# A change to a kernel

A Trainium2 kernel in raw Bass. Each change is traced through the code before it is run; then its result is given, and at the end why.

## The inputs

From the reference program:

~~~python
D_MODEL = 1024
BATCH = 1
SEQ = 512
DEPTH = 1
N_HEADS = 8
HEAD_DIM = D_MODEL // (2 * N_HEADS)
V_DIM = 2 * HEAD_DIM
ATT_QK_WIDTH = N_HEADS * 2 * HEAD_DIM
ATT_V_WIDTH = N_HEADS * V_DIM
ROPE_DIM = HEAD_DIM // 4
ROPE_THETA = 500000.0
Q_BLOCK = 128
POOL_WINDOWS = (2, 4, 8, 16)
N_POOL_GROUPS = 4
POOL_GROUP_IN = 128
POOL_WIDTH = N_POOL_GROUPS * POOL_GROUP_IN
POOL_GROUP_OUT = D_MODEL // N_POOL_GROUPS
N_BRANCHES = 2
D_FF = 4 * D_MODEL
IN_WIDTH = 2 * ATT_QK_WIDTH + ATT_V_WIDTH + POOL_WIDTH + N_BRANCHES * D_MODEL
RMS_EPS = 1e-6
SB_HEADS = 8
SB_HEAD_DIM = 64
SB_WIDTH = SB_HEADS * SB_HEAD_DIM
CONV_WIDTH = D_MODEL // 2
CONV_K = 3
MEM_LEN = 256
MEM_HEADS = 4
MEM_HEAD_DIM = D_MODEL // MEM_HEADS
FFN_HIDDEN = -(-8 * D_MODEL // (3 * 256)) * 256
EPS = 1e-6
IN_SPLITS = (SB_WIDTH, SB_WIDTH, SB_WIDTH, CONV_WIDTH, CONV_WIDTH, CONV_WIDTH, D_MODEL, D_MODEL)
IN_WIDTH_2 = sum(IN_SPLITS)
_drawn_inputs = setup_inputs
def setup_inputs(seed=0):
    out = dict(first_inputs(seed))
    for name, value in second_inputs(seed + 1).items():
        if name != "x":
            out[name + "_2"] = value
    return out
def setup_inputs(seed=0):
    import zlib
    import numpy as np
    out = dict(_drawn_inputs(seed))
    spreads = {}
    factors = {'lam_k1': 3.373,
     'lam_q2': 3.578,
     'subln_g': 5.017,
     'norm_mem_q_2': 8.0,
     'norm_mem_kv_2': 7.405,
     'norm_ffn_2': 8.0}
    for name, (base, spread) in spreads.items():
        noise = np.random.default_rng([zlib.crc32(name.encode()), seed]).standard_normal(out[name].shape)
        drawn = base * np.exp(spread * noise) if base else spread * noise
        out[name] = __import__('jax').numpy.asarray(drawn.astype(out[name].dtype))
    for name, factor in factors.items():
        out[name] = (out[name] * factor).astype(out[name].dtype)
    return out
~~~

## The kernel

This version passes the check below. Parts that the changes do not touch are left out, as marked.

~~~python
import math
from contextlib import ExitStack
import numpy as np
import concourse.bass as bass
from concourse import mybir
F32 = mybir.dt.float32
F32R = mybir.dt.float32r
I32 = mybir.dt.int32
ALU = mybir.AluOpType
ACT = mybir.ActivationFunctionType
AX = mybir.AxisListType.X
P = 128
S = 512
D = 1024
EPS = 1e-6
HEAD = 64
# ... lines 17 to 34 left out
ROT = slice(48, 80)
NRAW, NW = 3, 3
ON_POOL = ()
TABLES = {ACT.Exp: ("exp_and_others", "natural_log_exp_and_others"), ACT.Tanh: ("exp_and_others",),
          ACT.Ln: ("natural_log_exp_and_others",), ACT.Sigmoid: ("sigmoid_and_others",), ACT.Sin: ("trig_and_small",),
# ... lines 40 to 43 left out
HEADS_A = [(NAMES_A[word[0]], int(word[1])) for word in ORDER_A.split()]
FIRST_A, WAIT_A, PACE_A, BACKLOG = 6, 2, 7 / 3, 6
SPARE = -1
FREED_BY = {2: 0, 3: 1, 4: 2, 5: 3, 7: 4}
GROUPS = ((0, 1), (2,), (3,))
# ... lines 49 to 55 stand in the diff
CLOSING_A = (("pv_a", 6), ("sq_a", 7), ("sq_lo", 8), ("ss_a", 9), ("rs_a", 10), ("op_a", 11))
CLOSING_LAST = (("pv_a", 6), ("sq_a", 7), ("ss_a", 8), ("rs_a", 9), ("op_a", 10))
WARM = 11
HALVED = 4
def plan():
    u = [("va0", 0, 512), ("va", (0, 0), 512)]
    u += [("va", (h, kp), 1024) for h in range(2) for kp in range(4) if (h, kp) != (0, 0)]
    for kind, i in HEADS_A:
# ... lines 64 to 70 left out
    u += [("vb", (0, kp), 1024) for kp in range(4)]
# ... lines 72 to 79 left out
    u += [("vm", (0, kp), 1024) for kp in range(4)]
    u += [("qm", n, 1024) for n in range(8)]
    u += [("vm", (1, kp), 1024) for kp in range(4)]
# ... lines 83 to 88 left out
class Order:
# ... lines 90 to 92 left out
        self.clock, self.jobs = 0, {}
# ... lines 94 to 117 left out
    def later(self, n, *step, first=False):
        at = self.jobs.setdefault(self.clock + n, [])
        at.insert(0 if first else len(at), step)
# ... lines 121 to 190 left out
    def build(self):
# ... lines 192 to 213 left out
        for k in range(9):
            at = between.setdefault((1 + k // 4, k % 4), [])
# ... lines 216 to 261 left out
        for n, (kind, i) in enumerate(HEADS_A):
# ... lines 263 to 309 left out
    def close_a(self):
# ... lines 311 to 324 left out
        for n in range(8):
            step = ("residual", "wo", n)
            if n < 3:
                self.put("part", self.unit_of[step], self.turn_of.get(step, SPARE), 6, 8)
# ... lines 329 to 344 left out
    def mlp(self):
# ... lines 346 to 352 left out
            self.down(q)
            for f in range(16 + 8 * q, 24 + 8 * q):
                self.up(f)
                self.put("up", f)
# ... lines 357 to 369 stand in the diff
        between = {(0, 3): [("norm2",)]}
        for k in range(9):
            at = between.setdefault((1 + k // 4, k % 4), [])
            if k < 8:
                at.append(("xn_mul", k))
            if k > 0:
                at.append(("xn_lo", k - 1))
        between[2, 3].append(("cols", "mix"))
        self.v_gemm("vb", 0, 4, between)
        for m in range(4):
            self.later((1, 1, 3, 3)[m], "vev", "vb", 0, m)
        self.later(4, "norm2b")
        for k in range(8):
            self.later(8 + 3 * k, "scale_x", k)
        self.put("mask_b")
        evac = {"qb": ("qk_b", 0), "kb": ("qk_b", 1), "ub": ("conv_u",), "gc": ("conv_g",), "gb": ("conv_y",)}
        for name, p in PAIRS_B:
            step = (evac[name][0], p, *evac[name][1:])
            self.gemm(name, p, step)
            self.later(0, *step)
            if (name, p) == ("kb", 0):
                self.attention_b(self.clock + 2)
            elif name == "gc":
                self.later(1, "taps", p)
            elif name == "gb":
                self.later(1, "conv_split", p)
        def gates(n):
            for w in range(2):
                self.gemm(("sa", "sb")[w], n, ("gate_b", n, w))
                self.later(0, "gate_b", n, w)
# ... lines 400 to 519 left out
    def tally(self, *kinds, each=1, but=()):
        n, at = 0, {}
# ... lines 522 to 526 left out
    def before(self, *kinds):
        prev, at = None, {}
# ... lines 529 to 533 left out
def program(nc, a, out):
    order = Order()
    steps, units, unit_of, turn_of, freed_by = order.steps, order.units, order.unit_of, order.turn_of, order.freed_by
    tally, before = order.tally, order.before
    unit_at = {u: n for n, u in enumerate((name, i) for name, i, _ in units)}
    ctx = ExitStack()
    with ctx:
        def sb(name, shape, dt=F32):
            return ctx.enter_context(nc.sbuf_tensor(name, shape, dt))
        def pb(name, shape):
            return ctx.enter_context(nc.psum_tensor(name, shape, F32))
        def sem(name):
            return ctx.enter_context(nc.semaphore(name))
# ... lines 547 to 550 left out
        T = sb("T", [P, 8, S])
# ... lines 552 to 556 left out
        QK = sb("QK", [P, 2, 8, S], F32R)
        QKh, QKl = QK[:, 0, :, :], QK[:, 1, :, :]
        WTh, WTl = sb("WTh", [P, 4, S], F32R), sb("WTl", [P, 4, S], F32R)
        ID = sb("ID", [P, P])
        ONE = sb("ONE", [P, P], F32R)
        MSK = sb("MSK", [P, S])
# ... lines 563 to 566 left out
        SC = pb("SC", [P, 2, S])
        TP = pb("TP", [P, 2, S])
# ... lines 569 to 589 left out
        SCm = SC[:, :, :].rearrange("p a (b m) -> p (a b) m", b=2)
        zbuf = [(MGh, MGl), (Vh, Vl)]
        merged = [(QKh, QKl, k) for k in range(4)] + [(Vh, Vl, k) for k in range(4)]
# ... lines 593 to 607 left out
        def columns_of(i):
            return slice(2 * P, 3 * P) if i == 0 else slice(0, (i + 1) * P)
        def weight_of(s, c):
            t = group_of(s)
            return T[:, (3 + t % 3, 6 + t % 2)[c], columns_of(s % 4)]
        def w_tile(v):
            name, i, c = units[v]
            if name == "f2" and i >= HALVED:
                at = slice((i - HALVED) * c, (i - HALVED + 1) * c)
                return LASTh[:, at], LASTl[:, at]
            return WH[:, v % NW, 0:c], WL[:, v % NW, 0:c]
        def gain(c, k):
# ... lines 620 to 627 stand in the diff
            return SC[:, 1, :] if name == "attn" else M[:, :]
        def cols_bank(name):
            return TP[:, 1, :] if name == "attn" else M[:, :]
        def pm(h, m):
# ... lines 632 to 645 left out
        d_gain, d_id, d_lam, d_f, d_pos, d_mask, d_cnt, d_mem, d_out = (sem(f"d_{n}") for n in (
            "gain", "id", "lam", "f", "pos", "mask", "cnt", "mem", "out"))
# ... lines 648 to 680 left out
        v_bank, v_hi, v_lo = sem("v_bank"), sem("v_hi"), sem("v_lo")
        VEV = tally("vev")
# ... lines 683 to 724 left out
        sb_done, sb_masked, sb_fail, sb_win = sem("sb_done"), sem("sb_masked"), sem("sb_fail"), sem("sb_win")
        SB = tally("scores_b", each=2)
        wb_all, wb_done = sem("wb_all"), sem("wb_done")
        WB = tally("weights_b")
        tb_done, wtb_hi, wtb_lo = sem("tb_done"), sem("wtb_hi"), sem("wtb_lo")
        TB = tally("turn_b", each=2)
# ... lines 731 to 752 left out
        block = ctx.enter_context(nc.Block())
        @block.sync
        def _(e):
            cst = a["cst"]
            for step in steps:
# ... lines 758 to 773 left out
                elif kind == "consts":
                    e.dma_start(ID[:, :], cst[:, K_ID:K_ID + P]).then_inc(d_id, 16)
# ... lines 776 to 778 left out
                    e.dma_start(MSK[:, :], cst[:, K_MA:K_MA + S]).then_inc(d_mask, 16)
# ... lines 780 to 809 left out
                        sl = slot(2 * p + j // 2, j % 2)
                        e.dma_start(QK[ROT, :, sl, :].bitcast(F32), T[32 * j:32 * j + 32, 1:3, :]).then_inc(d_rout, 16)
                elif kind == "mask_b":
                    e.wait_ge(sa_max, 2 * SA["scores_a", 7, 3])
# ... lines 814 to 820 stand in the diff
                    e.wait_ge(out_done, OUT[step])
                    e.dma_start(out[n][:, hs], X[:, n, hs]).then_inc(d_out, 16)
            e.wait_ge(d_out, 16 * 16)
        @block.tensor
        def _(e):
            def mm(dst, st, mv, start=False, stop=False):
                return e.matmul(dst, st, mv, start=start, stop=stop, skip_group_check=True)
            def moving(name, i, k):
# ... lines 829 to 832 left out
                if name == "dn":
                    hi, lo = zbuf[i // 8 % 2]
                    return hi[:, k, :], lo[:, k, :]
                if name in ("f0", "f1", "f2"):
                    hi, lo = zbuf[int(name[1]) % 2]
                    return hi[:, k, :], lo[:, k, :]
                if name == "mx":
                    hi, lo, j = merged[k]
                    return hi[:, j, :], lo[:, j, :]
# ... lines 842 to 870 left out
            def g_bank(g):
                if g < 2:
                    e.wait_ge(v_lo, VEV["vev", "va", 0, g])
# ... lines 874 to 877 left out
            def m_bank(step):
                last = M_BEFORE[step]
                if last is None:
                    e.wait_ge(v_lo, VEV["vev", "va", 0, 3])
# ... lines 882 to 885 left out
            def chunks(u, g, k0, k1):
                name, i, width = units[u]
                dst = SC[:, 0, :] if g == SPARE else G[:, g % 2, 0:MEM] if name == "km" else G[:, g % 2, :]
# ... lines 889 to 894 left out
                for k in range(k0, k1):
                    c = slice(k * P, (k + 1) * P)
                    wh, wl = WH[:, u % NW, c], WL[:, u % NW, c]
                    hi, lo = moving(name, i, k)
# ... lines 899 to 901 left out
                    mm(dst, wh, hi, start=(k == 0))
                    if first:
                        e.wait_ge(*first[1])
                    mm(dst, wh, lo)
# ... lines 906 to 908 left out
                    t = mm(dst, wl, hi, stop=last)
                    if last:
                        t.then_inc(unit_done, 1)
            v_banks = {("va", 0): (G[:, 0, :], G[:, 1, :], O[:, :], M[:, :]),
                       ("va", 1): (SC[:, 0, :], SC[:, 1, :], TP[:, 0, :], TP[:, 1, :]),
                       ("vb", 0): (SC[:, 0, :], SC[:, 1, :], TP[:, 0, :], TP[:, 1, :]),
                       ("vm", 0): (TP[:, 0, :], TP[:, 1, :]), ("vm", 1): (O[:, :], M[:, :])}
            n = SA["scores_a", 7, 3]
            v_free = {("va", 1, 0): (lam_exp, 1), ("va", 1, 1): (ms_done, NRM["norm", "attn"]),
# ... lines 918 to 924 stand in the diff
            def pv_heads(bank, weights, v_of, vcol):
                c = slice(vcol * P, (vcol + 1) * P)
                wth, wtl = weights
                for j in range(4):
                    v = v_of(j)
                    mm(bank[:, j * P:S], Vh[:, v, c], wth[:, j, j * P:S], start=(j == 0))
                    mm(bank[:, j * P:S], Vh[:, v, c], wtl[:, j, j * P:S])
                    t = mm(bank[:, j * P:S], Vl[:, v, c], wth[:, j, j * P:S], stop=(j == 3))
                return t
            for step in steps:
                kind, arg = step[0], step[1:]
                if kind == "ones":
                    e.wait_ge(ones_set, 1)
                    for _ in range(WARM):
                        e.matmul(SC[:, 0, 0:P], ONEF, ONEF, start=True, stop=True)
                elif kind == "v_first":
# ... lines 941 to 945 left out
                    for m in range(4):
                        mm(banks[m], MGh[:, 0, m * P:(m + 1) * P], wh, start=True)
                    e.wait_ge(*lo_of[u])
                    for m in range(4):
                        mm(banks[m], MGh[:, 0, m * P:(m + 1) * P], wl)
                    e.wait_ge(x_lo, 1)
                    for m in range(4):
                        t = mm(banks[m], MGl[:, 0, m * P:(m + 1) * P], wh)
                    t.then_inc(unit_done, 1)
                elif kind == "mm":
                    u, g, part = arg
                    n = units[u][2] // P
                    chunks(u, g, 4 * part, min(n, 4) if part == 0 else n)
# ... lines 959 to 983 left out
                elif kind == "vmm":
                    u, m = arg
                    name, at, width = units[u]
# ... lines 987 to 993 left out
                    for kk, k in enumerate(ks):
                        c = slice(m * P, (m + 1) * P)
                        if name == "vm":
                            hi, lo = WTmh[:, k, c], WTml[:, k, c]
                        else:
                            hi, lo = MGh[:, k, c], MGl[:, k, c]
# ... lines 1000 to 1016 left out
                elif kind == "lam":
                    e.wait_ge(lam_prod, 1)
                    e.matmul(SC[:, 0, 0:2], ONEF[0:HEAD, :], LP, start=True, stop=True).then_inc(lam_sum, 1)
                elif kind == "norm":
# ... lines 1021 to 1023 left out
                    if ("acc_hi", arg[0]) in SQH:
# ... lines 1025 to 1027 left out
                        mm(M[:, :], ONE[:, :], SQl, stop=True).then_inc(sum_done, 1)
# ... lines 1029 to 1048 left out
                elif kind == "wp":
# ... lines 1050 to 1063 left out
                    mm(M[:, :], wl, MGh[:, 7, :], stop=True).then_inc(wp_first if j == 0 else unit_done, 1)
                elif kind == "scores_a":
                    h, i = arg
                    n = (i + 1) * P
                    sq_, sk_ = slot(h, 0), slot(h, 1)
                    qs = slice(i * P, (i + 1) * P)
# ... lines 1070 to 1072 left out
                    for part in range(3):
                        for c in range(2):
                            r = slice(c * HEAD, (c + 1) * HEAD)
                            q, k = ((QKh, QKh), (QKh, QKl), (QKl, QKh))[part]
                            if part == 0 and (h, i) == (0, 0):
                                e.wait_ge(v_lo, VEV["vev", "va", 1, c])
                            elif part == 0 and i != 1:
                                e.wait_ge(sa_max, 2 * SA[step] - 3 + c)
                            t = mm(SC[:, c, columns_of(i)], q[r, sq_, qs], k[r, sk_, 0:n], start=(part == 0), stop=(part == 2))
                            if part == 2:
                                t.then_inc(sa_done, 1)
                elif kind == "turn_a":
                    h, i = arg
                    src = weight_of(4 * h + i, 0)
                    if h == 0 and i < 2:
                        e.wait_ge(v_lo, VEV["vev", "va", 1, 2 + i])
# ... lines 1089 to 1093 left out
                    for j in range(i + 1):
                        t = e.transpose(TP[:, i % 2, j * P:(j + 1) * P], src[:, j * P:(j + 1) * P], ID[:, :])
                    t.then_inc(turned, 1)
                elif kind == "pv_a":
                    h = arg[0]
                    if h in (0, 4):
                        e.wait_ge(v_lo, VEV["vev", "va", h // 4, 3])
# ... lines 1101 to 1104 left out
                elif kind == "ss_a":
                    h = arg[0]
                    m_bank(step)
                    if h < 7:
                        e.wait_ge(oq_hi, OQH["sq_a", h])
                        mm(M[:, :], ONE[:, :], MGh[:, h, :], start=True)
                        e.wait_ge(oq_lo, OQH["sq_a", h])
                        mm(M[:, :], ONE[:, :], MGl[:, h, :], stop=True).then_inc(ss_done, 1)
                    else:
# ... lines 1114 to 1149 stand in the diff
                    for c, bank in enumerate((O, M)):
                        if p > 0:
                            e.wait_ge(ob_lo, 2 * p - 1 + c)
                        elif c == 0:
                            e.wait_ge(v_lo, VEV["vev", "vb", 0, 3])
# ... lines 1155 to 1157 left out
                        e.wait_ge(wtb_lo, 8 * p + 7 + c)
                        pv_heads(bank, turned_of(c), lambda j: j, p).then_inc(pvb_done, 1)
                elif kind == "scores_m":
                    h = arg[0]
                    for m in range(4):
# ... lines 1163 to 1169 stand in the diff
                            c = 2 * h + kk
                            qs = slice(m * P, (m + 1) * P)
                            if m == 0:
                                e.wait_ge(km_hi, c + 1)
                                e.wait_ge(qm_hi, QM["qm", c])
                            mm(dst, MGh[:, c, qs], QMh[:, c, :], start=(kk == 0))
                            if m == 0:
                                e.wait_ge(g_empty, EMPTY["km", c])
                            mm(dst, MGh[:, c, qs], QMl[:, c, :])
                            if m == 0:
                                e.wait_ge(qm_lo, QM["qm", c])
                            t = mm(dst, MGl[:, c, qs], QMh[:, c, :], stop=(kk == 1))
                        t.then_inc(sm_done, 1)
                elif kind == "turn_m":
                    h = arg[0]
                    e.wait_ge(sm_done2, 4 * (h + 1))
                    for mb in range(2):
                        if h == 0:
                            e.wait_ge(v_lo, VEV["vev", "vm", 0, mb])
                        else:
                            e.wait_ge(tm_lo, 2 * (h - 1) + mb + 1)
                        for m in range(4):
                            t = e.transpose(TP[:, mb, m * P:(m + 1) * P], pm(h, m)[:, mb * P:(mb + 1) * P], ID[:, :])
                        t.then_inc(tm_done, 1)
                elif kind == "pv_m":
                    h = arg[0]
                    for dd in range(2):
# ... lines 1197 to 1202 left out
                        elif h == 2:
                            e.wait_ge(v_lo, VEV["vev", "vm", 1, dd])
                        else:
                            e.wait_ge(om_lo, 2 * (h - 1) + dd + 1)
                        for mb in range(2):
# ... lines 1208 to 1210 left out
                            e.wait_ge(v_lo, VEV["vev", "vm", col // S, mb])
# ... lines 1212 to 1217 left out
        def _(e):
# ... lines 1219 to 1223 left out
            def hi(dst, src, scale=1.0):
                return e.activation(dst, src, ACT.Copy, scale=scale)
            def root(ms, r, n):
# ... lines 1227 to 1230 left out
                e.activation(r, r, ACT.Exp, scale=-0.5).then_inc(r_exp, 1)
            x_of = {"mlp": "wo", "mq": "mx", "ffn": "om", "fin": "f2"}
            for step in steps:
# ... lines 1234 to 1314 left out
                elif kind == "lam":
                    table(ACT.Exp)
                    e.wait_ge(lam_sum, 1)
                    e.activation(LE, SC[:, 0, 0:2], ACT.Exp).then_inc(lam_exp, 1)
                elif kind == "vev":
# ... lines 1320 to 1334 left out
                    hi(Vh[:, v, :], src, 1.0 if name == "vm" else RC[:, m:m + 1]).then_inc(v_hi, 1)
# ... lines 1336 to 1340 left out
                elif kind == "sines":
# ... lines 1342 to 1345 left out
                    e.activation(SIN, A0, ACT.Sin, scale=SGN).then_inc(sin_done, 1)
                elif kind == "qk":
# ... lines 1348 to 1351 left out
                    hi(QKh[:, slot(h, w), :], G[:, turn_of[step] % 2, :], HEAD ** -0.5 if w == 0 else 1.0).then_inc(qk_hi, 1)
# ... lines 1353 to 1356 left out
                elif kind == "gate":
# ... lines 1358 to 1369 left out
                    e.activation(gate_of(h, w), G[:, turn_of[step] % 2, :], ACT.Tanh, scale=0.5).then_inc(g_moved, 1)
# ... lines 1371 to 1433 left out
                elif kind == "rs_a":
# ... lines 1435 to 1443 left out
                    e.activation(rs, rs, ACT.Exp, scale=-0.5).then_inc(rs_done, 1)
# ... lines 1445 to 1458 left out
                        else:
                            e.wait_ge(unit_done, {0: unit("wo", 7), 2: unit("dn", 7), 3: unit("dn", 15)}[q])
                    e.wait_ge(z_done, UP[step])
                    hi(zbuf[q % 2][0][:, c, :], T[:, 5 + 2 * (f % 2), :]).then_inc(z_hi, 1)
# ... lines 1463 to 1469 stand in the diff
                elif kind == "conv_u":
                    p = arg[0]
                    if p == 0:
                        e.wait_ge(xn_lo, 16)
# ... lines 1474 to 1481 left out
                        e.wait_ge(cy_lo, p)
                    hi(F[:, 1, :], F[:, 0, :], conv_tap(p, 2)).then_inc(c_first, 1)
                elif kind == "conv_split":
                    p = arg[0]
# ... lines 1486 to 1512 stand in the diff
                        r = slice(c * HEAD, (c + 1) * HEAD)
                        e.wait_ge(pvb_done, 2 * p + 1 + c)
                        hi(MGh[r, p, :], bank[r, :]).then_inc(ob_hi, 1)
                elif kind == "gate_b":
                    n, w = arg
                    table(ACT.Sigmoid)
# ... lines 1519 to 1525 left out
                    e.activation(sgb[n % 2][w], G[:, turn_of[step] % 2, :], ACT.Sigmoid).then_inc(g_moved, 1)
# ... lines 1527 to 1560 left out
                elif kind == "turn_m":
# ... lines 1562 to 1564 left out
                    for mb in range(2):
                        e.wait_ge(tm_done, 2 * h + mb + 1)
                        hi(Vh[:, 2 * (h % 2) + mb, :], TP[:, mb, :]).then_inc(tm_hi, 1)
# ... lines 1568 to 1597 left out
        def _(e):
            for step in steps:
# ... lines 1600 to 1606 left out
                elif kind == "sq" and arg[1] > 0:
# ... lines 1608 to 1611 left out
                    e.tensor_tensor(acc, acc, sqs[arg[1] % 2], ALU.add).then_inc(acc_done, 1)
# ... lines 1613 to 1618 left out
                elif kind == "sq_half" and arg[0] < 7:
# ... lines 1620 to 1626 left out
                    e.tensor_tensor(F[:, 0, hs], F[:, 0, hs], F[:, 1 + n % 2, hs], ALU.add).then_inc(fh_acc, 1)
        @block.vector
        def _(e):
            def lo(dst, src, hi, scale=None):
                if scale is None:
                    return e.tensor_tensor(dst, src, hi.bitcast(F32), ALU.subtract)
                return e.scalar_tensor_tensor(dst, src, scale, hi.bitcast(F32), ALU.mult, ALU.subtract)
            n_root = [0]
            def refine(ms, r, tmp):
# ... lines 1636 to 1641 left out
                e.scalar_tensor_tensor(r, tmp, 1.5, r, ALU.add, ALU.mult).then_inc(r_done, 1)
            n_win = 0
            for step in steps:
                kind, arg = step[0], step[1:]
                if kind == "split" and lo_of[arg[0]][0] is w_lo_dve:
# ... lines 1647 to 1650 left out
                    lo(wl, RAW[:, v % NRAW, 0:c], wh).then_inc(w_lo_dve, 1)
# ... lines 1652 to 1657 left out
                elif kind == "x_first_lo":
                    e.wait_ge(x_first, 1)
                    lo(MGl[:, 0, :], X[:, 0, :], MGh[:, 0, :], gain(G_ATTN, 0)).then_inc(x_lo, 1)
                elif kind == "xsplit":
                    st, k = arg
                    e.wait_ge(x_hi, XSH[step])
                    h_, l_ = (MGh, MGl) if st in (0, 2) else (XGh, XGl)
                    lo(l_[:, k, :], X[:, k, :], h_[:, k, :], gain(GAINS[st], k)).then_inc(x_lo, 1)
# ... lines 1666 to 1681 left out
                elif kind == "x_lo":
                    k = arg[0]
                    e.wait_ge(xn_hi, k + 1)
                    lo(XGl[:, k, :], X[:, k, :], XGh[:, k, :]).then_inc(xn_lo, 1)
# ... lines 1686 to 1693 left out
                elif kind == "xn_lo":
                    k = arg[0]
                    e.wait_ge(xn_hi, 9 + k)
                    lo(XGl[:, k, :], F[:, k % 2, :], XGh[:, k, :]).then_inc(xn_lo, 1)
                elif kind == "sq_lo":
                    h = arg[0]
                    e.wait_ge(oq_hi, OQH["sq_a", h])
                    lo(MGl[:, h, :], head_of(h), MGh[:, h, :]).then_inc(oq_lo, 1)
                elif kind == "acc_lo":
                    e.wait_ge(sq_hi, SQH["acc_hi", arg[0]])
                    lo(SQl, STAT[arg[0]][0], SQh).then_inc(sq_lo, 1)
                elif kind == "norm":
# ... lines 1706 to 1711 left out
                    e.tensor_scalar(ms, norm_bank(arg[0])[:, 0:n], 1.0 / D, EPS, ALU.mult, ALU.add).then_inc(ms_done, 1)
                    refine(ms, r, tmp)
                elif kind == "norm_half":
                    hs = slice(arg[0] * MEM, (arg[0] + 1) * MEM)
                    e.wait_ge(sum_done, SUM[step])
                    e.tensor_scalar(T[:, 6, hs], M[:, hs], 1.0 / D, EPS, ALU.mult, ALU.add).then_inc(ms_done, 1)
                    refine(T[:, 6, hs], RB[:, hs], T[:, 7, hs])
                elif kind == "norm2":
                    e.wait_ge(z_hi, UP["up", 31])
                    e.wait_ge(sum_done, SUM[step] - 1)
                    e.tensor_scalar(T[:, 6, :], M[:, :], EPS / D, EPS * EPS, ALU.mult, ALU.add).then_inc(n2_step, 1)
                    e.wait_ge(sum_done, SUM[step])
                    e.wait_ge(n2_step, 1)
                    e.scalar_tensor_tensor(T[:, 4, :], O[:, :], 1.0 / D, T[:, 6, :], ALU.mult, ALU.add).then_inc(ms_done, 1)
# ... lines 1726 to 1733 left out
                elif kind == "lam_prod":
                    e.wait_ge(d_lam, 16)
                    e.tensor_tensor(LP, SM[0:HEAD, 8:12:2], SM[0:HEAD, 9:12:2], ALU.mult).then_inc(lam_prod, 1)
# ... lines 1737 to 1740 left out
                elif kind == "vev":
# ... lines 1742 to 1747 left out
                    e.wait_ge(v_hi, VEV[step])
                    lo(Vl[:, v, :], src, Vh[:, v, :], None if name == "vm" else RC[:, m:m + 1]).then_inc(v_lo, 1)
                elif kind == "angles" and arg[0] == 0:
# ... lines 1751 to 1758 left out
                    e.tensor_scalar(A1, A1, MAGIC, None, ALU.add).then_inc(rot_step, 1)
                    e.wait_ge(rot_step, 4)
                    e.tensor_scalar(A1, A1, MAGIC, None, ALU.subtract).then_inc(rot_step, 1)
                elif kind == "angles" and arg[0] == 1:
                    for j, c in enumerate((C1, C2, C3)):
                        e.wait_ge(rot_step, 5 + j)
                        e.scalar_tensor_tensor(A0, A1, -c, A0, ALU.mult, ALU.add).then_inc(rot_step, 1)
                elif kind == "angles":
# ... lines 1767 to 1769 left out
                    e.tensor_tensor(A2, A2, A0, ALU.add).then_inc(rot_step, 1)
                    e.wait_ge(rot_step, 10)
                    e.tensor_scalar(A2, A2, math.pi / 2, None, ALU.add).then_inc(rot_step, 1)
# ... lines 1773 to 1775 left out
                elif kind == "qk":
# ... lines 1777 to 1779 left out
                    lo(QKl[:, slot(h, w), :], g, QKh[:, slot(h, w), :], HEAD ** -0.5 if w == 0 else None).then_inc(
                        g_empty, 1)
                elif kind == "rot_raw":
                    p = arg[0]
                    e.wait_ge(d_rin, 64 * (p + 1))
                    e.tensor_tensor(T[:, 0, :], T[:, 0, :], T[:, 1, :], ALU.add).then_inc(r_raw, 1)
# ... lines 1786 to 1797 left out
                elif kind == "rot_add":
# ... lines 1799 to 1801 left out
                    e.tensor_tensor(T[:, 0, :], T[:, 0, :], T[:, 2, :], ALU.add).then_inc(r_sum, 1)
                elif kind == "rot_lo":
                    p = arg[0]
                    e.wait_ge(r_hi, p + 1)
                    lo(RTl, T[:, 0, :], RTh).then_inc(r_lo, 1)
                elif kind == "win":
# ... lines 1808 to 1815 left out
                    e.tensor_tensor(F[:, dst, w:S], F[:, src, w:S], F[:, src, 0:S - w], ALU.add).then_inc(win_step, 1)
# ... lines 1817 to 1831 left out
                elif kind == "diff_lo":
                    d_ = F[:, (2, 1, 2, 1)[arg[0]], :]
                    e.wait_ge(pd_hi, PDH["diff_hi", arg[0]])
                    lo(MGl[:, 7, :], d_, MGh[:, 7, :]).then_inc(pd_lo, 1)
# ... lines 1836 to 1852 left out
                elif kind == "weights_a":
# ... lines 1854 to 1863 left out
                    e.scalar_tensor_tensor(w_, w_, RL[:, j:j + 1], p_, ALU.mult, ALU.add).then_inc(wa_done, 1)
                elif kind == "wt_a":
# ... lines 1866 to 1870 left out
                    lo(WTl[:, 0:n, c], v, WTh[:, 0:n, c]).then_inc(wt_lo, 1)
# ... lines 1872 to 1878 left out
                elif kind == "mix_o":
# ... lines 1880 to 1883 left out
                    e.scalar_tensor_tensor(m, m, 1.0, head_of(h), ALU.add, ALU.mult).then_inc(mr_first, 1)
                elif kind == "mix_y":
# ... lines 1886 to 1889 left out
                    e.scalar_tensor_tensor(pooled(h), y, 1.0, pooled(h), ALU.add, ALU.mult).then_inc(y_gated, 1)
                elif kind == "sum_a":
# ... lines 1892 to 1895 left out
                    e.tensor_tensor(m, m, pooled(h), ALU.add).then_inc(mr_done, 1)
                elif kind == "sum_lo":
                    h = arg[0]
                    e.wait_ge(mg_hi, MRH["sum_hi", h])
                    lo(MGl[:, h, :], gate_of(h, 0), MGh[:, h, :]).then_inc(mg_lo, 1)
                elif kind == "residual":
# ... lines 1902 to 1909 left out
                    e.tensor_tensor(X[:, n, :], X[:, n, :], bank, ALU.add).then_inc(g_empty, 1)
                elif kind == "up":
# ... lines 1912 to 1924 left out
                    lo(zl[:, c, :], z, zh[:, c, :]).then_inc(z_lo, 1)
# ... lines 1926 to 1931 left out
                elif kind == "qk_b":
# ... lines 1933 to 1935 left out
                    lo(QKl[:, s, :], G[:, turn_of[step] % 2, :], QKh[:, s, :], HEAD ** -0.5 if w == 0 else None).then_inc(
# ... lines 1937 to 1942 left out
                elif kind == "taps":
# ... lines 1944 to 1946 left out
                    e.scalar_tensor_tensor(c[:, 1:S], v[:, 0:S - 1], conv_tap(p, 1), c[:, 1:S], ALU.mult,
                                           ALU.add).then_inc(c_taps, 1)
                    e.wait_ge(c_taps, 2 * p + 1)
                    e.scalar_tensor_tensor(c[:, 2:S], v[:, 0:S - 2], conv_tap(p, 0), c[:, 2:S], ALU.mult,
                                           ALU.add).then_inc(c_taps, 1)
# ... lines 1952 to 1954 left out
                    e.wait_ge(c_taps, 2 * arg[0] + 2)
                    e.tensor_tensor(c, c, G[:, turn_of[step] % 2, :], ALU.mult).then_inc(g_empty, 1)
                elif kind == "conv_split":
                    p = arg[0]
# ... lines 1959 to 1991 stand in the diff
                        r = slice(c * HEAD, (c + 1) * HEAD)
                        e.wait_ge(ob_hi, 2 * p + 1 + c)
                        lo(MGl[r, p, :], bank[r, :], MGh[r, p, :]).then_inc(ob_lo, 1)
                elif kind == "branch":
# ... lines 1996 to 2000 left out
                elif kind == "merge_b":
# ... lines 2002 to 2004 left out
                    e.tensor_tensor(u0, u0, u1, ALU.add).then_inc(mb_sum, 1)
                    e.wait_ge(mb_hi, MB[step])
                    lo(L[:, k, :], u0, H[:, k, :]).then_inc(mb_lo, 1)
                elif kind == "mem_split":
# ... lines 2009 to 2017 left out
                    lo(WTml[:, k, :], y, WTmh[:, k, :]).then_inc(mem_lo, 1)
                elif kind == "km":
                    n = arg[0]
                    e.wait_ge(km_hi, n + 1)
                    lo(QMl[:, n, :], G[:, turn_of[step] % 2, 0:MEM], QMh[:, n, :]).then_inc(g_empty, 1)
                elif kind == "qm":
# ... lines 2024 to 2032 left out
                    lo(MGl[:, c, :], tq, MGh[:, c, :]).then_inc(qm_lo, 1)
# ... lines 2034 to 2046 left out
                elif kind == "turn_m":
                    h = arg[0]
                    for mb in range(2):
                        v = 2 * (h % 2) + mb
                        e.wait_ge(tm_hi, 2 * h + mb + 1)
                        lo(Vl[:, v, :], TP[:, mb, :], Vh[:, v, :]).then_inc(tm_lo, 1)
                elif kind == "pv_m":
                    h = arg[0]
                    for dd in range(2):
                        c = 2 * h + dd
                        e.wait_ge(om_hi, c + 1)
                        lo(MGl[:, c, :], (O[:, :], M[:, :])[dd], MGh[:, c, :]).then_inc(om_lo, 1)
# ... lines 2059 to 2065 left out
                elif kind == "fu":
# ... lines 2067 to 2078 left out
                    lo(zl[:, c, :], u_, zh[:, c, :]).then_inc(ff_lo, 1)
                elif kind == "res_half":
# ... lines 2081 to 2086 left out
                    e.tensor_tensor(X[:, n, hs], X[:, n, hs], G[:, turn_of[step] % 2, 0:MEM], ALU.add).then_inc(g_empty, 1)
# ... lines 2088 to 2164 left out
~~~

## The check

Each version is built for the chip and then run in the instruction-level simulator with its race detector on. The run must end, and the outputs must be finite and agree with the reference within bounds. A version can fail by a data race, a semaphore race, a deadlock, NaN or inf, wrong values, a read of memory that it has not written, or a refusal by the build. The simulator fills memory that was never written with NaN and refuses most reads of bytes that still belong to an earlier tile.

## Change 1, to the kernel above

~~~diff
--- before.py
+++ after.py
@@ -49,7 +49,7 @@
 STAGES_A = (("exp_a", 1), ("weights_a", 2), ("turn_a", 4), ("wt_a", 5))
 STAGES_B = (("fail_b", 1), ("weights_b", 2), ("turn_b", 4), ("wt_b", 5))
 CLOSING_B = (("pv_b", 6), ("out_b", 7))
-PACE_B = 2.25
+PACE_B = 3
 ORDER_B = "q0 k0 u0 q1 k1 c0 g0 u1 c1 q2 k2 g1 q3 k3 u2 c2 g2 u3 c3 g3"
 NAMES_B = {"q": "qb", "k": "kb", "u": "ub", "c": "gc", "g": "gb"}
 PAIRS_B = [(NAMES_B[word[0]], int(word[1])) for word in ORDER_B.split()]
@@ -357,13 +357,13 @@
         self.down(2)
         self.down(3)
     def attention_b(self, start):
-        for s in range(16):
-            p, i = s // 4, s % 4
-            o = start + int(s * PACE_B) - self.clock
-            self.later(o, "scores_b", p, i)
+        for t in range(12):
+            p, g = t // 3, t % 3
+            o = start + t * PACE_B - self.clock
+            self.later(o, "scores_b", p, g)
             for kind, n in STAGES_B:
-                self.later(o + n, kind, p, i)
-            if i == 3:
+                self.later(o + n, kind, p, g)
+            if g == 2:
                 for kind, n in CLOSING_B:
                     self.later(o + n, kind, p)
     def block_b(self):
@@ -620,8 +620,10 @@
             return GN[:, c + k:c + k + 1]
         def conv_tap(p, i):
             return GN[:, G_CONV + 3 * p + i:G_CONV + 3 * p + i + 1]
-        def weight_pair(s, n):
-            return T[:, 2 * (s % 2):2 * (s % 2) + 2, 0:n]
+        def weight_pair(t, at):
+            return T[:, 2 * (t % 2):2 * (t % 2) + 2, at]
+        def blocks_before(p, g):
+            return 4 * p + GROUPS[g][0]
         def turned_of(c):
             return ((WTh[:, :, :], WTl[:, :, :]), (QK[:, 0, 4:8, :], QK[:, 1, 4:8, :]))[c]
         def norm_bank(name):
@@ -814,7 +816,7 @@
                     for c in range(2):
                         e.dma_start(MSK[:, c * P:(c + 1) * P], cst[:, K_MB:K_MB + P]).then_inc(d_mask, 16)
                 elif kind == "mem_load":
-                    e.wait_ge(tb_done, TB["turn_b", 3, 3])
+                    e.wait_ge(tb_done, TB["turn_b", 3, 2])
                     e.dma_start(T[:, 0:4, :], a["mem"]).then_inc(d_mem, 16)
                 elif kind == "out":
                     n, hs = arg[0], slice(arg[1] * MEM, (arg[1] + 1) * MEM)
@@ -918,7 +920,7 @@
                       ("va", 1, 3): (col_done, COL["cols", "attn"]),
                       ("vb", 0, 0): (sa_max, 2 * n - 1), ("vb", 0, 1): (sa_max, 2 * n),
                       ("vb", 0, 2): (wt_lo, TURN["turn_a", 7, 2]), ("vb", 0, 3): (wt_lo, TURN["turn_a", 7, 3]),
-                      ("vm", 0, 0): (wtb_lo, TB["turn_b", 3, 3] - 1), ("vm", 0, 1): (wtb_lo, TB["turn_b", 3, 3]),
+                      ("vm", 0, 0): (wtb_lo, 2 * 16 - 1), ("vm", 0, 1): (wtb_lo, 2 * 16),
                       ("vm", 1, 0): (om_lo, 3), ("vm", 1, 1): (om_lo, 4)}
             m_free = {"mlp": (ss_ln, 8), "mem": (ob_lo, PVB["pv_b", 3]), "mq": (ms_done, NRM["norm", "mem"]),
                       "ffn": (om_lo, 8)}
@@ -1114,36 +1116,41 @@
                         e.wait_ge(o_sq, PVA["pv_a", h])
                         e.matmul(M[:, :], ONEF, head_of(h), start=True, stop=True).then_inc(ss_done, 1)
                 elif kind == "scores_b":
-                    p, i = arg
-                    s, n = 4 * p + i, (i + 1) * P
+                    p, g = arg
                     sq_, sk_ = 2 * (p % 2), 2 * (p % 2) + 1
-                    qs = slice(i * P, (i + 1) * P)
-                    if i == 0:
+                    if g == 0:
                         e.wait_ge(qkb_hi, QKB["qk_b", p, 1])
                         e.wait_ge(g_empty, EMPTY["qk_b", p, 1])
-                    for part in range(3):
-                        for c in range(2):
-                            r = slice(c * HEAD, (c + 1) * HEAD)
-                            q, k = ((QKh, QKh), (QKh, QKl), (QKl, QKh))[part]
-                            if part == 0 and s == 0:
-                                e.wait_ge(v_lo, VEV["vev", "vb", 0, c])
-                            elif part == 0:
-                                e.wait_ge(sb_win, s)
-                            t = mm(SC[:, c, 0:n], q[r, sq_, qs], k[r, sk_, 0:n], start=(part == 0), stop=(part == 2))
-                            if part == 2:
-                                t.then_inc(sb_done, 1)
+                    for i in GROUPS[g]:
+                        qs = slice(i * P, (i + 1) * P)
+                        for part in range(3):
+                            for c in range(2):
+                                r = slice(c * HEAD, (c + 1) * HEAD)
+                                q, k = ((QKh, QKh), (QKh, QKl), (QKl, QKh))[part]
+                                if part == 0 and (p, i) == (0, 0):
+                                    e.wait_ge(v_lo, VEV["vev", "vb", 0, c])
+                                elif part == 0 and i != 1:
+                                    e.wait_ge(sb_win, 3 * p + g)
+                                t = mm(SC[:, c, columns_of(i)], q[r, sq_, qs], k[r, sk_, 0:(i + 1) * P], start=(part == 0),
+                                       stop=(part == 2))
+                                if part == 2 and i == GROUPS[g][-1]:
+                                    t.then_inc(sb_done, 1)
                 elif kind == "turn_b":
-                    p, i = arg
-                    s, n = 4 * p + i, (i + 1) * P
-                    e.wait_ge(wb_done, s + 1)
+                    p, g = arg
+                    n_before = blocks_before(p, g)
+                    e.wait_ge(wb_done, n_before + len(GROUPS[g]))
                     for c in range(2):
-                        if s == 0:
+                        if n_before == 0:
                             e.wait_ge(v_lo, VEV["vev", "vb", 0, 2 + c])
+                        elif g == 1:
+                            e.wait_ge(wtb_lo, 2 * n_before - 2 + 2 * c)
                         else:
-                            e.wait_ge(wtb_lo, 2 * s - 1 + c)
-                        for j in range(i + 1):
-                            t = e.transpose(TP[:, c, j * P:(j + 1) * P], weight_pair(s, n)[:, c, j * P:(j + 1) * P],
-                                            ID[:, :])
+                            e.wait_ge(wtb_lo, 2 * n_before - 1 + c)
+                        for i in GROUPS[g]:
+                            at = columns_of(i)
+                            for j in range(i + 1):
+                                block = slice(at.start + j * P, at.start + (j + 1) * P)
+                                t = e.transpose(TP[:, c, block], weight_pair(3 * p + g, block)[:, c, :], ID[:, :])
                         t.then_inc(tb_done, 1)
                 elif kind == "pv_b":
                     p = arg[0]
@@ -1163,7 +1170,7 @@
                         dst = SC[:, m // 2, (m % 2) * MEM:(m % 2 + 1) * MEM]
                         if m % 2 == 0:
                             if h == 0:
-                                e.wait_ge(sb_win, 16)
+                                e.wait_ge(sb_win, 12)
                             else:
                                 e.wait_ge(sm_exp, 4 * h - 2 + m)
                         for kk in range(2):
@@ -1463,7 +1470,7 @@
                 elif kind == "qk_b":
                     p, w = arg
                     if w == 0 and p >= 2:
-                        e.wait_ge(sb_done, SB["scores_b", p - 2, 3])
+                        e.wait_ge(sb_done, SB["scores_b", p - 2, 2])
                     e.wait_ge(unit_done, gemm_done(step))
                     hi(QKh[:, 2 * (p % 2) + w, :], G[:, turn_of[step] % 2, :], HEAD ** -0.5 if w == 0 else 1.0).then_inc(
                         qkb_hi, 1)
@@ -1486,27 +1493,28 @@
                     e.wait_ge(g_empty, EMPTY["conv_y", p])
                     hi(MGh[:, 4 + p, :], F[:, 1, :]).then_inc(cy_hi, 1)
                 elif kind == "fail_b":
-                    p, i = arg
-                    s, n = 4 * p + i, (i + 1) * P
+                    p, g = arg
+                    t = 3 * p + g
+                    at = slice(0, (3 if g == 0 else g + 2) * P)
                     table(ACT.Sigmoid)
-                    if s == 0:
+                    if t == 0:
                         e.wait_ge(r_done, NRM["norm2b",])
                     else:
-                        e.wait_ge(wb_done, s)
-                    e.wait_ge(sb_masked, s + 1)
-                    e.activation(T[:, 4:6, 0:n], SC[:, :, 0:n], ACT.Sigmoid, scale=-1.0).then_inc(sb_fail, 1)
-                    if s >= 2:
-                        e.wait_ge(tb_done, 2 * s - 2)
-                    e.activation(weight_pair(s, n), SC[:, :, 0:n], ACT.Sigmoid).then_inc(sb_win, 1)
+                        e.wait_ge(wb_done, blocks_before(p, g))
+                    e.wait_ge(sb_masked, t + 1)
+                    e.activation(T[:, 4:6, at], SC[:, :, at], ACT.Sigmoid, scale=-1.0).then_inc(sb_fail, 1)
+                    if t >= 2:
+                        e.wait_ge(tb_done, 2 * t - 2)
+                    e.activation(weight_pair(t, at), SC[:, :, at], ACT.Sigmoid).then_inc(sb_win, 1)
                 elif kind == "wt_b":
-                    p, i = arg
-                    s, n = 4 * p + i, i + 1
+                    p, g = arg
                     for c in range(2):
-                        if i == 0 and p > 0:
+                        if g == 0 and p > 0:
                             e.wait_ge(pvb_done, 2 * p - 1 + c)
-                        e.wait_ge(tb_done, 2 * s + 1 + c)
-                        v = TP[:, c, 0:n * P].rearrange("p (j q) -> p j q", q=P)
-                        hi(turned_of(c)[0][:, 0:n, i * P:(i + 1) * P], v).then_inc(wtb_hi, 1)
+                        e.wait_ge(tb_done, 2 * (3 * p + g) + 1 + c)
+                        for i in GROUPS[g]:
+                            v = TP[:, c, columns_of(i)].rearrange("p (j q) -> p j q", q=P)
+                            hi(turned_of(c)[0][:, 0:i + 1, i * P:(i + 1) * P], v).then_inc(wtb_hi, 1)
                 elif kind == "out_b":
                     p = arg[0]
                     for c, bank in enumerate((O, M)):
@@ -1959,33 +1967,41 @@
                     e.wait_ge(cy_hi, p + 1)
                     lo(MGl[:, 4 + p, :], F[:, 1, :], MGh[:, 4 + p, :]).then_inc(cy_lo, 1)
                 elif kind == "scores_b":
-                    p, i = arg
-                    s = 4 * p + i
-                    dg = SC[:, :, i * P:(i + 1) * P]
-                    if s == 0:
+                    p, g = arg
+                    t = 3 * p + g
+                    if t == 0:
                         e.wait_ge(d_mask, 48)
-                    e.wait_ge(sb_done, 2 * s + 2)
-                    e.tensor_tensor(dg, dg, MSK[:, 0:2 * P].rearrange("p (c k) -> p c k", c=2), ALU.add).then_inc(sb_masked, 1)
+                    e.wait_ge(sb_done, 2 * t + 2)
+                    if g == 0:
+                        dg = SC[:, :, P:3 * P].rearrange("p c (i k) -> p c i k", i=2)
+                        mask = MSK[:, 0:2 * P].rearrange("p (i k) -> p i k", i=2).unsqueeze(1).to_broadcast([P, 2, 2, P])
+                    else:
+                        dg = SC[:, :, (g + 1) * P:(g + 2) * P]
+                        mask = MSK[:, 0:2 * P].rearrange("p (c k) -> p c k", c=2)
+                    e.tensor_tensor(dg, dg, mask, ALU.add).then_inc(sb_masked, 1)
                 elif kind == "weights_b":
-                    p, i = arg
-                    s, n = 4 * p + i, (i + 1) * P
-                    W_, fail = weight_pair(s, n), T[:, 4:6, 0:n]
-                    e.wait_ge(sb_fail, s + 1)
-                    for c in range(2):
-                        back = T[:, 4 + c, 0:n][:, ::-1]
-                        e.tensor_tensor_scan(back, back, back, 1.0, ALU.mult, ALU.min).then_inc(wb_all, 1)
-                    e.wait_ge(wb_all, 2 * s + 2)
-                    e.wait_ge(sb_win, s + 1)
-                    e.tensor_tensor(W_[:, :, 0:n - 1], W_[:, :, 0:n - 1], fail[:, :, 1:n], ALU.mult).then_inc(wb_done, 1)
+                    p, g = arg
+                    t = 3 * p + g
+                    e.wait_ge(sb_fail, t + 1)
+                    for i in GROUPS[g]:
+                        for c in range(2):
+                            back = T[:, 4 + c, columns_of(i)][:, ::-1]
+                            e.tensor_tensor_scan(back, back, back, 1.0, ALU.mult, ALU.min).then_inc(wb_all, 1)
+                    e.wait_ge(sb_win, t + 1)
+                    for i in GROUPS[g]:
+                        n = (i + 1) * P
+                        W_, fail = weight_pair(t, columns_of(i)), T[:, 4:6, columns_of(i)]
+                        e.wait_ge(wb_all, 2 * (4 * p + i + 1))
+                        e.tensor_tensor(W_[:, :, 0:n - 1], W_[:, :, 0:n - 1], fail[:, :, 1:n], ALU.mult).then_inc(wb_done, 1)
                 elif kind == "wt_b":
-                    p, i = arg
-                    s, n = 4 * p + i, i + 1
+                    p, g = arg
                     for c in range(2):
                         h_, l_ = turned_of(c)
-                        v = TP[:, c, 0:n * P].rearrange("p (j q) -> p j q", q=P)
-                        at = slice(i * P, (i + 1) * P)
-                        e.wait_ge(wtb_hi, 2 * s + 1 + c)
-                        lo(l_[:, 0:n, at], v, h_[:, 0:n, at]).then_inc(wtb_lo, 1)
+                        for i in GROUPS[g]:
+                            v = TP[:, c, columns_of(i)].rearrange("p (j q) -> p j q", q=P)
+                            at = slice(i * P, (i + 1) * P)
+                            e.wait_ge(wtb_hi, 2 * blocks_before(p, g) + (c + 1) * len(GROUPS[g]))
+                            lo(l_[:, 0:i + 1, at], v, h_[:, 0:i + 1, at]).then_inc(wtb_lo, 1)
                 elif kind == "out_b":
                     p = arg[0]
                     for c, bank in enumerate((O, M)):
~~~

### Trace

1. The hunks in order.
   - `PACE_B`: 2.25 becomes 3.
   - `attention_b`: 12 groups (p, g) replace 16 blocks (p, i).
   - `weight_pair(t, at)` takes a column slice of `T[:, 0:4]`; `blocks_before` is new.
   - `mem_load`: key (3, 2) of TB.
   - `v_free` for vm: constants 31 and 32 on `wtb_lo`.
   - PE `scores_b` and `turn_b`: loops over `GROUPS[g]`, banks SC and TP, `sb_done`, `tb_done`.
   - `scores_m`: `sb_win` 12.
   - ACT `qk_b`, `fail_b`, `wt_b`: `T[:, 4:6]`, weight slots, `wtb_hi`.
   - DVE `scores_b`, `weights_b`, `wt_b`: MSK, scans, `wb_all`, `wb_done`, `wtb_lo`.

2. Timing. The old starts were `int(s * 2.25)`: s = 4, 8, 12 gave 9, 18, 27, and the last blocks s = 3, 7, 15 gave 6, 15, 33. The new starts are 3t: t = 3, 6, 9 give 9, 18, 27, and t = 2, 5, 11 give 6, 15, 33. Each head pair therefore begins and ends at its former tick, and `CLOSING_B` lands on the same ticks. `PACE_B` is an integer, so the `jobs` keys stay integers without `int()`.

3. Could the new order make a cycle? Relative to the start, group t has scores at 3t, fail 3t+1, weights 3t+2, turn 3t+4, wt 3t+5.
   - Scores t+1 at 3t+3 need the win activation of 3t+1.
   - Fail t+1 at 3t+4 needs weights t (3t+2) and turn t-1 (3t+1).
   - Turn t+1 at 3t+7 needs wt t (3t+5).
   - `wt_b` with g = 0 at 9p+5 needs `pv_b` of p-1 at 9p+3.

   Every producer is at an earlier tick. For p >= 2, `qk_b` waits for `SB["scores_b", p - 2, 2]`, whose scores sit at tick 6 or 15, exactly as (p-2, 3) did. No cycle appears in the printed order.

4. Score layout. `columns_of(0)` is 256:384 and `columns_of(1)` is 0:256, so group 0 fills 0:384 without overlap; groups 1 and 2 fill 0:384 and 0:512. Does the second `start=True` in one bank spoil the first block? The Trainium skill's PSUM page says `first_mm` clears bits over the bank, not data. Block i = 0 has issued all three parts for both c before i = 1 starts, so no open group loses its bits. The two 64-row tiles write different banks, c = 0 and c = 1.

5. SC reuse. For t = 0 the wait is on `v_lo`; t = 1 waits `sb_win` 1; t = 3 (p = 1, i = 0) waits 3; t = 11 waits 11. Block i = 1 has no wait, but i = 0 of the same group already waited on the same queue. `sb_win` rises once per group, after the win activation, the last reader of SC. `sb_done` rises only where `i == GROUPS[g][-1]`, twice per group. DVE waits `2 * t + 2`: 2, 4, ..., 24. Matmuls complete in program order by the TensorE page, so i = 0 is covered. `scores_m` needs 12, the new total.

6. The mask. For g = 0, `SC[:, :, P:3 * P]` splits into columns 128:256, the diagonal of i = 1 (its keys 128:256), and 256:384, the only block of i = 0. Both need the triangle. MSK columns 0:256 hold two copies from the `mask_b` DMAs, and the first DVE group waits `d_mask` 48 = 16 + 32. For g = 1 the diagonal is 256:384, for g = 2 it is 384:512, and `(g + 1) * P` gives both.
   Is the [P, 2, 2, P] operand legal? It has three free dimensions, and the DVE page gives tensor_tensor three 3-D patterns with partitions counted apart. The mask strides are 0, 128, 1; dg's are 512, 128, 1. Only one input is in PSUM, and the output is fp32. The shapes agree.

7. ACT `fail_b`. `at` is 0:384, 0:384, 0:512, all written in SC. Before overwriting `T[:, 4:6]` it waits `wb_done` at 4p, 4p+2 or 4p+3, the count of blocks in earlier groups, so their multiplies are finished. Slot t % 2 is reused after `tb_done` 2t-2: t = 2 waits 2 (turn 0), t = 11 waits 20 (turn 9). That is the slot's previous user, and its transposes are the last readers.

8. DVE `weights_b`. Scans add two per block to `wb_all`. Group 0 of p = 0 ends at 4; the multiply waits 2 for i = 0 and 4 for i = 1. p = 1, g = 1 (i = 2) waits 14 = 2 * 7. The last waits 32 = 2 * 16. Each scan stays in its block's slice, so the reversed scan of i = 0 covers 256:384 and cannot carry into 0:256. The multiply uses `W_[:, :, 0:n - 1]` and `fail[:, :, 1:n]` relative to the slice, n = 128 or 256. All SBUF inputs start at partition 0, so the quadrant hazard does not arise.

9. PE `turn_b`. It waits `wb_done` 4p+2, 4p+3, 4p+4, full groups. Does `wtb_lo` release the right bank? DVE increments in the order c0 (i0, i1), c1 (i0, i1), then two for g = 1 and two for g = 2. After base 8p: group 0 ends c0 at +2 and c1 at +4; group 1 at +5, +6; group 2 at +7, +8.
   - g = 1 waits 2(4p+2)-2+2c = 8p+2 and 8p+4.
   - g = 2 waits 2(4p+3)-1+c = 8p+5, 8p+6.
   - g = 0, p > 0 waits 8p-1, 8p, the last two of pair p-1.

   All match. `block = slice(...)` shadows the outer `block`, but it is a local of this engine's function, and the decorators are evaluated outside it. The source slice and the TP slice are the same columns, each 128 wide.

10. `wt_b`. ACT waits `tb_done` 2t+1+c, the transposes of that c. DVE waits `wtb_hi` 8p+2, 8p+4 for g = 0, 8p+5+c for g = 1, 8p+7+c for g = 2, so ACT has finished every block of that bank before DVE reads it: no ACT and DVE collision in one TP bank. The view of `columns_of(i)` has i+1 blocks, matching `0:i + 1`. ACT overwrites the turned buffers only after `pvb_done` 2p-1+c. `pv_b` waits 8p+7+c, the last low part of each c.

11. Totals. `wtb_lo` ends at 32, so 31 and 32 in `v_free` free TP banks 0 and 1. `tb_done` ends at 24, equal to `TB["turn_b", 3, 2]` with `each=2`, so `mem_load` overwrites `T[:, 0:4]` after the last transposes. `WB` now counts steps while `wb_done` counts blocks; every printed wait uses explicit block counts. Whether an omitted line uses `WB` cannot be seen.

12. Weighing. No fault was met. The riskiest access is the group-0 transposes into a TP bank still being read, closed by `e.wait_ge(wtb_lo, 2 * n_before - 2 + 2 * c)` together with the DVE increment order. What remains uncertain is the four-dimensional broadcast mask and omitted uses of changed counts. The forecast is that the version passes.

Verdict before the run: it passes the check (chance of passing: 88 in 100).

### Result

The version passed the check. It also gave the right result on a Trainium2 chip.

## Why change 1 passed

A near version failed with a data race:

~~~text
PsumBankConflict: PSUM bank conflict (core 0): DVE READ(TP) and the earlier Activation READ(TP) both use PSUM bank 4, partitions 0-31, and nothing orders them: the earlier instruction is Activation instruction #468 and engine DVE is only synchronized with Activation instructions through #467.
Prior Instruction I-11164 : ACT Activation out=[dt.float32r@WTh_set+128:[[2048, 128], [512, 2], [1, 128]]] in=[dt.float32@TP_set:[[1024, 128], [1, 256]], 0, 1, 0] func=ActivationFunctionType.Copy  update:S[wtb_hi]++1
[cut]
~~~

From that version to this one:

~~~diff
--- before.py
+++ after.py
@@ -1171,5 +1171,5 @@
                         if m % 2 == 0:
                             if h == 0:
-                                e.wait_ge(sb_win, 16)
+                                e.wait_ge(sb_win, 12)
                             else:
                                 e.wait_ge(sm_exp, 4 * h - 2 + m)
@@ -1996,5 +1996,4 @@
                 elif kind == "wt_b":
                     p, g = arg
-                    n_done = 2 * blocks_before(p, g)
                     for c in range(2):
                         h_, l_ = turned_of(c)
@@ -2002,6 +2001,5 @@
                             v = TP[:, c, columns_of(i)].rearrange("p (j q) -> p j q", q=P)
                             at = slice(i * P, (i + 1) * P)
-                            n_done += 1
-                            e.wait_ge(wtb_hi, n_done)
+                            e.wait_ge(wtb_hi, 2 * blocks_before(p, g) + (c + 1) * len(GROUPS[g]))
                             lo(l_[:, 0:i + 1, at], v, h_[:, 0:i + 1, at]).then_inc(wtb_lo, 1)
                 elif kind == "out_b":
~~~

The easiest place to break is the turn evacuation of group 0. `GROUPS[0]` is (0, 1), so ACT now reads one TP bank twice per c, in the order c0 i0, c0 i1, c1 i0, c1 i1, and DVE reads the same bank for the low parts.

The deciding rule comes from the skill's PSUM page, and the message applies it: two engines may not be in one bank and quadrant at once, reads against reads included.

The version keeps this with `e.wait_ge(wtb_hi, 2 * blocks_before(p, g) + (c + 1) * len(GROUPS[g]))`. For group 0 that is 8p+2 for c = 0 and 8p+4 for c = 1, so ACT has finished both reads of the bank first.

The near version counted `n_done += 1`, so its first low part waited only for 8p+1. The message shows it: DVE is synchronized through Activation #467, while #468 reads 256 columns of TP into `WTh_set+128`, which fits c = 0, i = 1. The DVE read is not named; it is likely the c = 0, i = 0 subtraction. The other line that differs, `e.wait_ge(sb_win, 16)`, is a separate fault that the message does not report: `sb_win` now ends at 12, so that wait could never be met.

In the kernel before, ACT read each bank once per block, so `2 * s + 1 + c` already meant that the bank's reads were over.

The trace in hindsight. The forecast was right. Step 10 decided it: it recounted the `wtb_hi` waits as 8p+2, 8p+4, 8p+5+c and 8p+7+c and concluded that ACT has left the bank before DVE reads it, which is the hazard of the near run. Step 12 instead names the group-0 transposes as the riskiest access; that one is closed too, by the waits recounted in step 9. Step 12 quotes the wrong wait for it, though: `2 * n_before - 2 + 2 * c` stands under `elif g == 1` and guards the group-1 transposes, while group 0 waits for `v_lo` at p = 0 and for `2 * n_before - 1 + c` after that, as step 9 has it. Step 8 gives n as 128 or 256, which holds for group 0 only; in groups 1 and 2 it is 384 and 512. Neither slip touches the forecast. The result settles the two doubts of step 12: the four-dimensional broadcast mask was accepted, and no omitted use of the changed counts broke the run. Step 11 left the use of `WB` in omitted lines open, and said so.

To carry over. When a change splits one engine's read of a PSUM bank into several, check that the other engine's wait counts all the reads of that bank, not only the one that produced its own operand.
